# A change to a kernel

A Trainium2 kernel in Tile. Each change is traced through the code before it is run; then its result is given, and at the end why.

## The inputs

From the reference program:

~~~python
D_MODEL = 1024
BATCH = 1
SEQ = 1024
DEPTH = 1
RWKV_WIDTH = D_MODEL // 2
RWKV_HEAD = 64
RWKV_HEADS = RWKV_WIDTH // RWKV_HEAD
DECAY_LORA = 64
AAA_LORA = 64
GATE_LORA = 128
LNX_EPS = 64e-5
DECAY_SCALE = math.exp(-0.5)
SSM_WIDTH = D_MODEL // 2
SSM_GROUP = 16
SSM_GROUPS = SSM_WIDTH // SSM_GROUP
SSM_STATE = 64
D_FF = 4 * D_MODEL
NORM_EPS = 1e-6
SHIFT_COLS = 3 * RWKV_WIDTH + DECAY_LORA + AAA_LORA + GATE_LORA
IN_COLS = SHIFT_COLS + SSM_WIDTH + 2 * D_MODEL
kernel_name = "rwkv7_s5_gated_hybrid"
_first_inputs = setup_inputs
_narrow_inputs = setup_inputs
~~~

The reference program's inputs, by name, type and shape:

~~~text
x: float32 [1, 1024, 1024]
norm1_g: float32 [1, 1024]
w_in: float32 [1, 1024, 4352]
mu_shift: float32 [1, 1792]
k_k: float32 [1, 512]
k_a: float32 [1, 512]
r_k: float32 [1, 8, 64]
w0: float32 [1, 512]
w_decay_up: float32 [1, 64, 512]
a0: float32 [1, 512]
w_aaa_up: float32 [1, 64, 512]
w_gate_up: float32 [1, 128, 512]
lnx_w: float32 [1, 512]
lnx_b: float32 [1, 512]
w_rwkv_proj: float32 [1, 512, 1024]
a_re: float32 [1, 32, 64]
a_im: float32 [1, 32, 64]
log_dt: float32 [1, 32]
b_re: float32 [1, 32, 64, 16]
b_im: float32 [1, 32, 64, 16]
c_re: float32 [1, 32, 16, 64]
c_im: float32 [1, 32, 16, 64]
d_skip: float32 [1, 512]
w_glu: float32 [1, 512, 2048]
b_glu: float32 [1, 2048]
w_out: float32 [1, 1024, 1024]
norm2_g: float32 [1, 1024]
w_ff_up: float32 [1, 1024, 4096]
w_ff_down: float32 [1, 4096, 1024]
norm_f_g: float32 [1024]
~~~

## The kernel

This version passes the check below.

~~~python
import math
from contextlib import ExitStack
import numpy as np
import concourse.bass as bass
import concourse.tile as tile
from concourse import mybir
from concourse._compat import with_exitstack
F32 = mybir.dt.float32
F32R = mybir.dt.float32r
I32 = mybir.dt.int32
AF = mybir.ActivationFunctionType
ALU = mybir.AluOpType
PSUM = bass.MemoryType.PSUM
DRAM = bass.MemoryType.DRAM
DEC = math.exp(-0.5)
MAGIC = 12582912.0
CST = {}
_o = 0
for _n, _w in (("ident", 128), ("bones", 128), ("cmat", 128), ("mAL", 128), ("mLO", 128),
               ("mG2", 64), ("mscan", 520), ("bones2", 2), ("ones", 1), ("mhalf", 8)):
    CST[_n] = (_o, _w)
    _o += _w
NCST = _o
COL = {}
_o = 0
for _n, _w in (("g1", 8), ("mu", 14), ("kk", 4), ("ka", 4), ("rk", 4), ("w0", 4), ("a0", 4),
               ("lnw", 4), ("lnb", 4), ("bglu", 16), ("g2", 8), ("gf", 8)):
    COL[_n] = (_o, _w)
    _o += _w
NCOL = _o
def shape_consts():
    c = np.zeros((128, NCST), np.float32)
    def put(n, a):
        o, w = CST[n]
        c[:, o:o + w] = a
    p = np.arange(128)
    h, t = (p // 64)[:, None], (p % 64)[:, None]
    s, i = (p // 64)[None], (p % 64)[None]
    put("ident", np.eye(128))
    put("bones", h == s)
    put("cmat", np.eye(128) - (h == s) / 64.0)
    put("mAL", (h != s) & (i < t))
    put("mLO", np.where((h == s) & (i < t), np.where(t // 32 == i // 32, -1.0, 1.0), 0.0))
    put("mG2", t <= np.arange(64)[None])
    m = np.ones(520)
    m[::65] = 0
    put("mscan", m[None])
    put("bones2", h == np.arange(2)[None])
    put("ones", 1.0)
    put("mhalf", -0.5)
    return c
def two_pi_parts():
    x = 2 * math.pi
    parts = []
    for _ in range(4):
        e = math.floor(math.log2(abs(x)))
        q = 2.0 ** (e - 9)
        v = math.floor(x / q) * q
        parts.append(v)
        x -= v
    return parts
@with_exitstack
def trunk(ctx, tc, A):
    nc = tc.nc
    PE, V, S, G, SY = nc.tensor, nc.vector, nc.scalar, nc.gpsimd, nc.sync
    def pool(name, bufs=1, space=None, c=None):
        kw = {} if space is None else {"space": space}
        return (c or ctx).enter_context(tc.tile_pool(name=name, bufs=bufs, **kw))
    cp = pool("const")
    wp = pool("wt", 2)
    dr = pool("scratch", 1, DRAM)
    ps_mm = pool("ps_mm", 4, PSUM)
    cst = cp.tile([128, NCST], F32, name="cst")
    SY.dma_start(out=cst, in_=A["cst"])
    col = cp.tile([128, NCOL], F32, name="col")
    SY.dma_start(out=col, in_=A["cols"])
    def K(n):
        o, w = CST[n]
        return cst[:, o:o + w]
    def P(n, i):
        o, w = COL[n]
        return col[:, o + i:o + i + 1]
    def PS(n):
        o, w = COL[n]
        return col[:, o:o + w]
    ident = K("ident")
    def ts(e, out, in0, s1, op0, s2=None, op1=None):
        if op1 is None:
            e.tensor_scalar(out=out, in0=in0, scalar1=s1, scalar2=None, op0=op0)
        else:
            e.tensor_scalar(out=out, in0=in0, scalar1=s1, scalar2=s2, op0=op0, op1=op1)
    def tt(out, a, b, op):
        V.tensor_tensor(out=out, in0=a, in1=b, op=op)
    def stt(out, a, s, b, op0, op1):
        V.scalar_tensor_tensor(out=out, in0=a, scalar=s, in1=b, op0=op0, op1=op1)
    def act(out, in_, f, **kw):
        S.activation(out=out, in_=in_, func=f, **kw)
    M_, A_, B_ = ALU.mult, ALU.add, ALU.subtract
    omu = cp.tile([128, 14], F32, name="omu")
    ts(V, omu, PS("mu"), -1.0, M_, 1.0, A_)
    hw0 = cp.tile([128, 4], F32, name="hw0")
    ts(V, hw0, PS("w0"), 0.5, M_)
    ha0 = cp.tile([128, 4], F32, name="ha0")
    ts(V, ha0, PS("a0"), 0.5, M_)
    hka = cp.tile([128, 4], F32, name="hka")
    ts(V, hka, PS("ka"), 0.5, M_)
    ohka = cp.tile([128, 4], F32, name="ohka")
    ts(V, ohka, PS("ka"), -0.5, M_, 1.0, A_)
    hbg = cp.tile([128, 8], F32, name="hbg")
    ts(V, hbg, col[:, COL["bglu"][0] + 8:COL["bglu"][0] + 16], 0.5, M_)
    rs = [cp.tile([128, 512], F32, name=f"rs{h}") for h in range(2)]
    def load_w(src, n):
        raw = wp.tile([128, n], F32, tag="wraw", name="wraw")
        SY.dma_start(out=raw, in_=src)
        hi = wp.tile([128, n], F32R, tag="whi", name="whi")
        act(hi, raw, AF.Copy)
        lo = wp.tile([128, n], F32R, tag="wlo", name="wlo")
        tt(lo, raw, hi.bitcast(F32), B_)
        return hi, lo
    def mmacc(out, w, nk, rhi, rlo, k0=0):
        hi, lo = w
        for k in range(nk):
            a = slice((k0 + k) * 128, (k0 + k) * 128 + 128)
            PE.matmul(out, lhsT=hi[:, a], rhs=rhi(k), start=(k == 0), stop=False)
            PE.matmul(out, lhsT=hi[:, a], rhs=rlo(k), start=False, stop=False)
            PE.matmul(out, lhsT=lo[:, a], rhs=rhi(k), start=False, stop=(k == nk - 1))
    def mmtile(p, tag="mm"):
        return p.tile([128, 512], F32, tag=tag, name=tag)
    def bcast_tok(get, src, n, psd):
        dup = get().rearrange("p (a b c) -> p a b c", a=4, b=n)
        V.tensor_copy(out=dup, in_=src.unsqueeze(3).to_broadcast([128, 4, n, 128 // n]))
        for j in range(4):
            PE.matmul(psd[:, j * 128:j * 128 + 128], lhsT=dup[:, j].rearrange("p a b -> p (a b)"),
                      rhs=ident, start=True, stop=True)
    def token_stat(pool_, psum_pool, tag, sq, rhs, n, scale, shift, op1):
        p = psum_pool.tile([128, 4, n], F32, tag=tag, name="stat")
        for j in range(4):
            PE.matmul(p[:, j, :], lhsT=sq[:, j * 128:j * 128 + 128], rhs=rhs, start=True, stop=True)
        m = pool_.tile([128, 4, n], F32, tag=f"stat{n}", name="statm")
        ts(V, m, p, scale, M_, shift, op1)
        G.tensor_tensor(out=m, in0=m, in1=K("mhalf")[:, 0:4 * n].rearrange("p (a b) -> p a b", b=n),
                        op=ALU.pow)
        return m
    uD = [dr.tile([128, 8, 128], F32, name=f"uD{i}") for i in range(4)]
    sD = [dr.tile([128, 8, 128], F32, name=f"sD{i}") for i in range(4)]
    yD = [dr.tile([128, 1024], F32, name=f"yD{i}") for i in range(4)]
    zD = {(n, i, h): dr.tile([128, 512], F32, name=f"zD{n}{i}{h}")
          for n in ("rm", "km", "vm") for i in range(4) for h in range(2)}
    eD = [[dr.tile([128, 512], F32, name=f"eD{i}{j}") for i in range(4)] for j in range(2)]
    ybD = [dr.tile([128, 1024], F32, name=f"ybD{i}") for i in range(8)]
    win = ctx.enter_context(ExitStack())
    wc_ = pool("wconst", 1, None, win)
    are_a = wc_.tile([128, 3, 16], F32, name="sa")
    SY.dma_start(out=are_a, in_=A["sa"])
    sct = wc_.tile([128, 2, 256], F32, name="sct")
    SY.dma_start(out=sct, in_=A["sc"])
    dskt = wc_.tile([16, 2, 16], F32, name="dskt")
    SY.dma_start(out=dskt, in_=A["dsk"])
    lora = wc_.tile([128, 512], F32, name="lora")
    SY.dma_start(out=lora, in_=A["lora"])
    wgate = wc_.tile([128, 512], F32, name="wgate")
    SY.dma_start(out=wgate, in_=A["wgate"])
    pwr = wc_.tile([128, 16, 9], F32, name="pwr")
    pwi = wc_.tile([128, 16, 9], F32, name="pwi")
    bbr = wc_.tile([128, 16, 16], F32, name="bbr")
    bbi = wc_.tile([128, 16, 16], F32, name="bbi")
    nci = wc_.tile([128, 16, 16], F32, name="nci")
    mag8 = wc_.tile([128, 16], F32, name="mag8")
    ce1 = wc_.tile([128, 16], F32, name="ce1")
    se1 = wc_.tile([128, 16], F32, name="se1")
    with tc.tile_pool(name="s5prep", bufs=1) as sp:
        cnt = [0]
        sbt = sp.tile([128, 2, 256], F32, name="sbt")
        SY.dma_start(out=sbt, in_=A["sb"])
        def nt(shape=(128, 16), dt=F32):
            cnt[0] += 1
            return sp.tile(list(shape), dt, name=f"sp{cnt[0]}")
        def exp_acc(out, x):
            n, r, q = nt(), nt(), nt()
            ts(V, n, x, 1.4426950408889634, M_, MAGIC, A_)
            ts(V, n, n, -MAGIC, A_)
            hi = 0.693359375
            lo = math.log(2.0) - hi
            stt(r, n, -hi, x, M_, A_)
            stt(r, n, -lo, r, M_, A_)
            ts(V, q, r, 1.0 / 5040, M_)
            for d in (720, 120, 24, 6, 2, 1):
                stt(q, q, 1.0 / d, r, A_, M_)
            ts(V, q, q, 1.0, A_)
            ts(V, n, n, -127.0, ALU.max, 127.0, ALU.min)
            b = nt(dt=I32)
            ts(V, b, n, 127.0, A_, 8388608.0, M_)
            tt(out, q, b.bitcast(F32), M_)
        tp = two_pi_parts()
        def sincos(sn, cs, x):
            m, r, v = nt(), nt(), nt()
            ts(V, m, x, 1.0 / (2 * math.pi), M_, MAGIC, A_)
            ts(V, m, m, -MAGIC, A_)
            stt(r, m, -tp[0], x, M_, A_)
            for q in tp[1:]:
                stt(r, m, -q, r, M_, A_)
            ts(V, r, r, 3.1415925, ALU.min, -3.1415925, ALU.max)
            act(sn, r, AF.Sin)
            ts(V, v, r, -1.0, M_)
            tt(v, v, r, ALU.min)
            ts(V, v, v, math.pi / 2, A_)
            act(cs, v, AF.Sin)
        are, aim, dt, x1, th, mag, sn, cs = [nt() for _ in range(8)]
        exp_acc(dt, are_a[:, 2, :])
        ts(V, are, are_a[:, 0, :], -1e-4, ALU.min)
        V.tensor_copy(out=aim, in_=are_a[:, 1, :])
        tt(x1, dt, are, M_)
        exp_acc(mag, x1)
        tt(th, dt, aim, M_)
        sincos(sn, cs, th)
        th8 = nt()
        ts(V, th8, th, 8.0, M_)
        sincos(se1, ce1, th8)
        tt(mag8, mag, mag, M_)
        tt(mag8, mag8, mag8, M_)
        tt(mag8, mag8, mag8, M_)
        V.memset(pwr[:, :, 0:1], 1.0)
        V.memset(pwi[:, :, 0:1], 0.0)
        abr, abi = pwr[:, :, 1], pwi[:, :, 1]
        tt(abr, mag, cs, M_)
        tt(abi, mag, sn, M_)
        t1, t2 = nt(), nt()
        for k in range(2, 9):
            tt(t1, abr, pwr[:, :, k - 1], M_)
            tt(t2, abi, pwi[:, :, k - 1], M_)
            tt(pwr[:, :, k], t1, t2, B_)
            tt(t1, abr, pwi[:, :, k - 1], M_)
            tt(t2, abi, pwr[:, :, k - 1], M_)
            tt(pwi[:, :, k], t1, t2, A_)
        den, nr, cr, ci = nt(), nt(), nt(), nt()
        tt(t1, are, are, M_)
        tt(t2, aim, aim, M_)
        tt(den, t1, t2, A_)
        V.reciprocal(out=den, in_=den)
        ts(V, nr, abr, -1.0, A_)
        tt(t1, nr, are, M_)
        tt(t2, abi, aim, M_)
        tt(cr, t1, t2, A_)
        tt(cr, cr, den, M_)
        tt(t1, abi, are, M_)
        tt(t2, nr, aim, M_)
        tt(ci, t1, t2, B_)
        tt(ci, ci, den, M_)
        br = sbt[:, 0].rearrange("p (a b) -> p a b", b=16)
        bi = sbt[:, 1].rearrange("p (a b) -> p a b", b=16)
        crb = cr.unsqueeze(2).to_broadcast([128, 16, 16])
        cib = ci.unsqueeze(2).to_broadcast([128, 16, 16])
        u1 = nt((128, 16, 16))
        tt(bbr, br, crb, M_)
        tt(u1, bi, cib, M_)
        tt(bbr, bbr, u1, B_)
        tt(bbi, bi, crb, M_)
        tt(u1, br, cib, M_)
        tt(bbi, bbi, u1, A_)
        ts(V, nci.rearrange("p a b -> p (a b)"), sct[:, 1], -1.0, M_)
        ce, se, xx, yy = [nt((128, 16, 128)) for _ in range(4)]
        V.memset(ce[:, :, 0:1], 1.0)
        V.memset(se[:, :, 0:1], 0.0)
        V.tensor_copy(out=ce[:, :, 1], in_=ce1)
        V.tensor_copy(out=se[:, :, 1], in_=se1)
        k = 1
        while k < 127:
            n = min(k, 127 - k)
            d = slice(k + 1, k + 1 + n)
            o = slice(1, 1 + n)
            ck = ce[:, :, k:k + 1].to_broadcast([128, 16, n])
            sk = se[:, :, k:k + 1].to_broadcast([128, 16, n])
            x, y = xx[:, :, 0:n], yy[:, :, 0:n]
            tt(x, ck, ce[:, :, o], M_)
            tt(y, sk, se[:, :, o], M_)
            tt(ce[:, :, d], x, y, B_)
            tt(x, ck, se[:, :, o], M_)
            tt(y, sk, ce[:, :, o], M_)
            tt(se[:, :, d], x, y, A_)
            k += n
        for i in range(4):
            SY.dma_start(out=eD[0][i], in_=ce[:, 4 * i:4 * i + 4, :].rearrange("p a b -> p (a b)"))
            SY.dma_start(out=eD[1][i], in_=se[:, 4 * i:4 * i + 4, :].rearrange("p a b -> p (a b)"))
    crr = sct[:, 0].rearrange("p (a b) -> p a b", b=16)
    cii = sct[:, 1].rearrange("p (a b) -> p a b", b=16)
    ps_sm = pool("ps_sm", 4, PSUM, win)
    s2p = pool("s2", 16, None, win)
    w1 = pool("w1", 1, None, win)
    w2 = pool("w2", 2, None, win)
    def s2(dt=F32):
        return s2p.tile([128, 512], dt, tag="s2", name="s2")
    def wdup():
        return w1.tile([128, 512], F32, tag="dup", name="dup")
    def sm(shape=(128, 512)):
        return ps_sm.tile(list(shape), F32, tag="sm", name="sm")
    carry = w1.tile([128, 14], F32, name="carry")
    abd = w1.tile([128, 8, 128], F32, name="abd")
    rbd = w1.tile([128, 8, 128], F32, name="rbd")
    BK = w1.tile([128, 8, 2, 64], F32, name="BK")
    G.memset(abd, 0.0)
    G.memset(rbd, 0.0)
    swp = w1.tile([128, 8, 65], F32, name="swp")
    G.memset(swp[:, :, 0:1], 0.0)
    Bt, Tbd, SC = [], [], []
    for i in range(2):
        b = w1.tile([128, 8, 3, 128], F32, name=f"Bt{i}")
        Bt.append(b)
        t = w1.tile([128, 8, 128], F32, name=f"Tbd{i}")
        G.memset(t, 0.0)
        Tbd.append(t)
    for i in range(4):
        SC.append(w1.tile([128, 64], F32, name=f"SC{i}"))
    def make_xg(h, xp, get, want_norm):
        hi, lo = [], []
        acc = w1.tile([128, 512], F32, tag="xacc", name="xacc") if want_norm else None
        for k in range(8):
            x = xp.tile([128, 512], F32, tag="xraw", name="xraw")
            SY.dma_start(out=x, in_=A["xT"][k, :, h * 512:h * 512 + 512])
            a, b = get(F32R), get(F32R)
            act(a, x, AF.Copy, scale=P("g1", k))
            stt(b, x, P("g1", k), a.bitcast(F32), M_, B_)
            hi.append(a)
            lo.append(b)
            if want_norm:
                if k == 0:
                    act(acc, x, AF.Square)
                else:
                    act(x, x, AF.Square)
                    tt(acc, acc, x, A_)
        return hi, lo, acc
    def norm_rstd(acc, out, p, get, pp, tag):
        m = token_stat(p, pp, tag, acc, K("ones"), 1, 1.0 / 1024, 1e-6, A_)
        pb = pp.tile([128, 512], F32, tag=tag, name="rsb")
        bcast_tok(get, m, 1, pb)
        S.copy(out=out, in_=pb)
    xg = {}
    def zcol(ct, h):
        hi, lo = xg[h]
        w = load_w(A["w_in"][ct], 1024)
        p = mmtile(ps_mm)
        mmacc(p, w, 8, lambda k: hi[k], lambda k: lo[k])
        return p
    def zmix(ct, h, out):
        p = zcol(ct, h)
        z = w2.tile([128, 513], F32, tag="z", name="z")
        tt(z[:, 1:513], p, rs[h], M_)
        if h == 0:
            G.memset(z[:, 0:1], 0.0)
            G.tensor_copy(out=carry[:, ct:ct + 1], in_=z[:, 512:513])
        else:
            G.tensor_copy(out=z[:, 0:1], in_=carry[:, ct:ct + 1])
        act(out, z[:, 1:513], AF.Copy, scale=omu[:, ct:ct + 1])
        stt(out, z[:, 0:512], P("mu", ct), out, M_, A_)
    la, sg = {}, {}
    def z_lora(h):
        la[h] = w2.tile([128, 512], F32, tag="la", name="la")
        zmix(12, h, la[h])
        act(la[h][0:64], la[h][0:64], AF.Tanh)
        sg[h] = w2.tile([128, 512], F32, tag="sg", name="sg")
        zmix(13, h, sg[h])
        act(sg[h], sg[h], AF.Tanh, scale=0.5)
        ts(V, sg[h], sg[h], 0.5, M_, 0.5, A_)
    def z_hp(hp, h):
        for n, ct in (("rm", hp), ("km", 4 + hp), ("vm", 8 + hp)):
            t = w2.tile([128, 512], F32, tag="zo", name="zo")
            zmix(ct, h, t)
            SY.dma_start(out=zD[n, hp, h], in_=t)
    def z_u(i, h):
        p = zcol(14 + i, h)
        ut = w2.tile([128, 8, 64], F32, tag="z", name="ut")
        tt(ut, p.rearrange("p (c s) -> p s c", s=8), rs[h].rearrange("p (c s) -> p s c", s=8), M_)
        G.dma_start(out=uD[i][:, :, h * 64:h * 64 + 64], in_=ut)
    lo64, hi64 = slice(0, 64), slice(64, 128)
    halves = ((lo64, 0), (hi64, 1))
    class U:
        pass
    def stage1(hp, h, slot):
        u = U()
        u.hp, u.h, u.slot = hp, h, slot
        rkv = []
        for n in ("km", "rm", "vm"):
            t = w1.tile([128, 512], F32, tag=n, name=n)
            SY.dma_start(out=t, in_=zD[n, hp, h])
            rkv.append(t)
        k, r, v = rkv
        cs = slice(hp * 128, hp * 128 + 128)
        B = Bt[slot]
        def c8(t):
            return t.rearrange("p (c i) -> p c i", i=64)
        pw, pa = sm(), sm()
        PE.matmul(pw, lhsT=lora[0:64, cs], rhs=la[h][0:64], start=True, stop=True)
        PE.matmul(pa, lhsT=lora[64:128, cs], rhs=la[h][64:128], start=True, stop=True)
        act(swp[:, :, 1:65], c8(pw), AF.Tanh, scale=0.5, bias=hw0[:, hp:hp + 1])
        ts(V, swp[:, :, 1:65], swp[:, :, 1:65], 0.5, M_, 0.5, A_)
        Wi = w1.tile([128, 8, 65], F32, tag="Wi", name="Wi")
        V.tensor_tensor_scan(out=Wi.rearrange("p a b -> p (a b)"), data0=K("mscan"),
                             data1=swp.rearrange("p a b -> p (a b)"), initial=0.0, op0=M_, op1=A_)
        Wp = w1.tile([128, 8, 65], F32, tag="Wp", name="Wp")
        act(Wp, Wi, AF.Exp, scale=-DEC)
        act(Wi, Wi, AF.Exp, scale=DEC)
        u.WC = w2.tile([128, 8], F32, tag="WC", name="WC")
        S.copy(out=u.WC, in_=Wp[:, :, 64])
        a = w1.tile([128, 512], F32, tag="a", name="a")
        act(a, pa, AF.Tanh, scale=0.5, bias=ha0[:, hp:hp + 1])
        km = w1.tile([128, 512], F32, tag="kmod", name="kmod")
        act(km, a, AF.Identity, scale=hka[:, hp:hp + 1], bias=ohka[:, hp:hp + 1])
        act(a, a, AF.Copy, scale=0.5, bias=0.5)
        sq = w1.tile([128, 512], F32, tag="sq", name="sq")
        act(sq, k, AF.Square, scale=P("kk", hp))
        m = token_stat(w2, ps_sm, "sm", sq, K("bones2"), 2, 1.0, 1e-24, ALU.max)
        pi = sm()
        bcast_tok(wdup, m, 2, pi)
        kkn = w1.tile([128, 512], F32, tag="kkn", name="kkn")
        stt(kkn, k, P("kk", hp), pi, M_, M_)
        tt(km, k, km, M_)
        tt(a, kkn, a, M_)
        rk = w1.tile([128, 512], F32, tag="sq", name="rk")
        stt(rk, r, P("rk", hp), km, M_, M_)
        for x, w, o in ((kkn, Wp, 0), (a, Wi, 1), (km, Wi, 1), (r, Wp, 1)):
            tt(c8(x), w[:, :, o:o + 64], c8(x), M_)
        for s, q in halves:
            S.copy(out=abd[s, :, q * 64:q * 64 + 64], in_=c8(kkn)[s])
        for s, q in halves:
            S.copy(out=BK[s, :, q, :], in_=c8(a)[s])
            S.copy(out=BK[s, :, 1 - q, :], in_=c8(km)[s])
        for s, q in halves:
            S.copy(out=rbd[s, :, q * 64:q * 64 + 64], in_=c8(r)[s])
            S.copy(out=B[s, :, 2 * q, 0:64], in_=c8(r)[s])
            tt(B[s, :, 2 * q, 64:128], ident[s, q * 64:q * 64 + 64].unsqueeze(1).to_broadcast([64, 8, 64]),
               u.WC[s].unsqueeze(2).to_broadcast([64, 8, 64]), M_)
        pbn = sm()
        PE.matmul(pbn, lhsT=K("bones"), rhs=rk, start=True, stop=True)
        u.bv = w2.tile([128, 512], F32, tag="bv", name="bv")
        tt(u.bv, pbn, v, M_)
        u.St = w2.tile([128, 8, 128], F32, tag="St", name="St")
        pv = sm((128, 8, 64))
        for c in range(8):
            PE.matmul(pv[0:64, c, :], lhsT=v[:, c * 64:c * 64 + 64], rhs=ident[:, 64:128], start=True, stop=True)
            PE.matmul(pv[64:128, c, :], lhsT=v[:, c * 64:c * 64 + 64], rhs=ident[:, 0:64], start=True, stop=True)
        S.copy(out=u.St[0:64, :, 64:128], in_=pv[0:64])
        S.copy(out=u.St[64:128, :, 0:64], in_=pv[64:128])
        for s, q in halves:
            d = u.St[s, 0, q * 64:q * 64 + 64]
            if h == 0:
                G.memset(d, 0.0)
            else:
                S.copy(out=d, in_=SC[hp][s])
        u.AL = w2.tile([128, 8, 128], F32, tag="AL", name="AL")
        u.LO = w2.tile([128, 8, 128], F32, tag="LO", name="LO")
        def mk(n, w=128):
            return K(n).unsqueeze(1).to_broadcast([128, 4, w])
        for b in range(2):
            b4 = slice(4 * b, 4 * b + 4)
            g1 = sm((128, 4, 128))
            for c in range(4):
                PE.matmul(g1[:, c, :], lhsT=abd[:, 4 * b + c, :],
                          rhs=BK[:, 4 * b + c].rearrange("p a b -> p (a b)"), start=True, stop=True)
            tt(u.LO[:, b4, :], g1, mk("mLO"), M_)
            tt(u.AL[:, b4, :], g1, mk("mAL"), M_)
            ta = sm((128, 4, 128))
            for c in range(4):
                PE.transpose(ta[:, c, :], abd[:, 4 * b + c, :], ident)
            for s, q in halves:
                S.copy(out=u.AL[s, b4, q * 64:q * 64 + 64], in_=ta[s, :, q * 64:q * 64 + 64])
        for s4 in range(4):
            p0 = s4 * 32
            SY.dma_start(out=LD[slot][s4].rearrange("c t i -> t c i"), in_=u.LO[p0:p0 + 32, :, p0:p0 + 32])
        for b in range(2):
            b4 = slice(4 * b, 4 * b + 4)
            g2 = sm((128, 4, 2, 64))
            for c in range(4):
                PE.matmul(g2[:, c].rearrange("p a b -> p (a b)"),
                          lhsT=BK[:, 4 * b + c].rearrange("p a b -> p (a b)"),
                          rhs=rbd[:, 4 * b + c, :], start=True, stop=True)
            for s, q in halves:
                mm_ = K("mG2")[s].unsqueeze(1).unsqueeze(1).to_broadcast([64, 4, 2, 64])
                tt(B[s, b4, 1 - q:3 - q, 0:64], g2[s], mm_, M_)
        wc = u.WC.unsqueeze(2).to_broadcast([128, 8, 128])
        bkf = BK.rearrange("p c a b -> p c (a b)")
        tt(bkf, bkf, wc, M_)
        for b in range(2):
            b4 = slice(4 * b, 4 * b + 4)
            tb = sm((128, 4, 2, 64))
            for c in range(4):
                PE.transpose(tb[:, c].rearrange("p a b -> p (a b)"), bkf[:, 4 * b + c, :], ident)
            for s, q in halves:
                S.copy(out=B[s, b4, 1 - q:3 - q, 64:128], in_=tb[s])
        return u
    LD = [[dr.tile([8, 32, 32], F32, name=f"LD{i}{j}") for j in range(4)] for i in range(2)]
    TD = [[dr.tile([8, 32, 32], F32, name=f"TD{i}{j}") for j in range(4)] for i in range(2)]
    def inverse(us):
        n = 32 * len(us)
        Mt = w1.tile([64, 32, 32], F32, tag="Mt", name="Mt")
        tmp = w1.tile([64, 256], F32, tag="Mtmp", name="Mtmp")
        for i, u in enumerate(us):
            for s4 in range(4):
                p0 = i * 32 + s4 * 8
                SY.dma_start(out=Mt[p0:p0 + 8], in_=LD[u.slot][s4])
        for i in range(1, 31):
            m = 31 - i
            tv = tmp[:, 0:m * i].rearrange("p (a b) -> p a b", b=i)
            lo_ = Mt[:, i + 1:32, i:i + 1].to_broadcast([64, m, i])
            ti = Mt[:, i:i + 1, 0:i].to_broadcast([64, m, i])
            tt(tv, lo_, ti, M_)
            tt(Mt[:, i + 1:32, 0:i], Mt[:, i + 1:32, 0:i], tv, A_)
        mf = Mt.rearrange("p a b -> p (a b)")
        V.memset(mf[:, 0:1024:33], 1.0)
        for i, u in enumerate(us):
            for s4 in range(4):
                p0 = i * 32 + s4 * 8
                SY.dma_start(out=TD[u.slot][s4], in_=Mt[p0:p0 + 8])
                q0 = s4 * 32
                SY.dma_start(out=Tbd[u.slot][q0:q0 + 32, :, q0:q0 + 32],
                            in_=TD[u.slot][s4].rearrange("c t i -> t c i"))
    def stage2(u):
        hp, h, B, T = u.hp, u.h, Bt[u.slot], Tbd[u.slot]
        py = sm()
        for b in range(2):
            b4 = slice(4 * b, 4 * b + 4)
            pp = sm((128, 4, 128))
            for c in range(4):
                PE.matmul(pp[:, c, :], lhsT=T[:, 4 * b + c, :], rhs=B[:, 4 * b + c, 1, :], start=True, stop=True)
            P1 = w1.tile([128, 4, 128], F32, tag="P1", name="P1")
            S.copy(out=P1, in_=pp)
            pq = sm((128, 4, 128))
            for c in range(4):
                PE.matmul(pq[:, c, :], lhsT=u.LO[:, 4 * b + c, :], rhs=P1[:, c, :], start=True, stop=True)
            tt(P1, P1, pq, B_)
            px = sm((128, 4, 128))
            for c in range(4):
                PE.matmul(px[:, c, :], lhsT=T[:, 4 * b + c, :], rhs=P1[:, c, :], start=True, stop=True)
            X = w1.tile([128, 4, 128], F32, tag="X", name="X")
            S.copy(out=X, in_=px)
            Z = []
            for s, q in halves:
                po = sm((128, 4, 128))
                for c in range(4):
                    PE.matmul(po[:, c, :], lhsT=u.AL[s, 4 * b + c, :], rhs=X[s, c, :], start=True, stop=True)
                z = w1.tile([128, 4, 128], F32, tag=f"Z{q}", name=f"Z{q}")
                tt(z, B[:, b4, 2 * q, :], po, B_)
                Z.append(z)
            for c in range(4):
                cc = 4 * b + c
                psn = sm((128, 64))
                for s, q in halves:
                    PE.matmul(psn[s], lhsT=Z[q][:, c, 64:128], rhs=u.St[:, cc, q * 64:q * 64 + 64],
                              start=True, stop=True)
                for s, q in halves:
                    dst = u.St[s, cc + 1, q * 64:q * 64 + 64] if cc < 7 else SC[hp][s]
                    S.copy(out=dst, in_=psn[s])
                for s, q in halves:
                    PE.matmul(py[s, cc * 64:cc * 64 + 64], lhsT=u.St[:, cc, q * 64:q * 64 + 64],
                              rhs=Z[q][:, c, 0:64], start=True, stop=True)
        ysb = w1.tile([128, 512], F32, tag="sq", name="ysb")
        S.copy(out=ysb, in_=py)
        pc = sm()
        PE.matmul(pc, lhsT=K("cmat"), rhs=ysb, start=True, stop=True)
        act(ysb, pc, AF.Square)
        yc = w1.tile([128, 512], F32, tag="kkn", name="yc")
        act(yc, pc, AF.Copy, scale=P("lnw", hp))
        m = token_stat(w2, ps_sm, "sm", ysb, K("bones2"), 2, 1.0 / 64, 64e-5, A_)
        pr = sm()
        bcast_tok(wdup, m, 2, pr)
        tt(yc, yc, pr, M_)
        stt(yc, yc, P("lnb", hp), u.bv, A_, A_)
        pg = sm()
        PE.matmul(pg, lhsT=wgate[:, hp * 128:hp * 128 + 128], rhs=sg[h], start=True, stop=True)
        tt(yc, yc, pg, M_)
        G.dma_start(out=yD[hp][:, h * 512:h * 512 + 512], in_=yc)
    def s5(qd):
        js = slice(4 * qd, 4 * qd + 4)
        def v4(t):
            return t.rearrange("p (j a b) -> p j a b", j=4, b=16)
        def v3(t):
            return t.rearrange("p (j a) -> p j a", j=4)
        def pb(t, k0):
            return t[:, js, k0:k0 + 8].unsqueeze(3).to_broadcast([128, 4, 8, 16])
        def xb(t):
            return t[:, js, :].unsqueeze(2).to_broadcast([128, 4, 8, 16])
        ug = []
        for g2 in range(2):
            t = s2()
            for q in range(8):
                SY.dma_start(out=v3(t)[q * 16:q * 16 + 16],
                             in_=uD[qd].rearrange("(j g c) s k -> g s c j k", g=2, c=16)[g2, 7 - q])
            ug.append(v3(t))
        Wr, Wm, Cr, Cm, t1 = s2(), s2(), s2(), s2(), s2()
        tt(v4(Wr), pb(pwr, 0), xb(bbr), M_)
        tt(v4(t1), pb(pwi, 0), xb(bbi), M_)
        tt(Wr, Wr, t1, B_)
        tt(v4(Wm), pb(pwr, 0), xb(bbi), M_)
        tt(v4(t1), pb(pwi, 0), xb(bbr), M_)
        tt(Wm, Wm, t1, A_)
        tt(v4(Cr), pb(pwr, 1), xb(crr), M_)
        tt(v4(t1), pb(pwi, 1), xb(cii), M_)
        tt(Cr, Cr, t1, B_)
        tt(v4(Cm), pb(pwi, 1), xb(crr), M_)
        tt(v4(t1), pb(pwr, 1), xb(cii), M_)
        stt(Cm, Cm, -1.0, t1, M_, B_)
        vl = []
        for W in (Wr, Wm):
            p = sm((128, 4, 128))
            for j in range(4):
                PE.transpose(p[:, j, :], v3(W)[:, j, :], ident)
            t = s2()
            S.copy(out=t, in_=p.rearrange("p a b -> p (a b)"))
            vl.append(v3(t))
        toep = []
        for s, g2 in halves:
            p = sm((128, 4, 128))
            for j in range(4):
                jj = 4 * qd + j
                PE.matmul(p[0:16, j, 0:16], lhsT=bbr[s, jj, :], rhs=crr[s, jj, :], start=True, stop=False)
                PE.matmul(p[0:16, j, 0:16], lhsT=bbi[s, jj, :], rhs=nci[s, jj, :], start=False, stop=True)
                PE.matmul(p[0:16, j, 16:128], lhsT=bbr[s, jj, :], rhs=v3(Cr)[s, j, 0:112], start=True, stop=False)
                PE.matmul(p[0:16, j, 16:128], lhsT=bbi[s, jj, :], rhs=v3(Cm)[s, j, 0:112], start=False, stop=True)
            st = s2()
            S.copy(out=st[0:16], in_=p[0:16].rearrange("p a b -> p (a b)"))
            td = w2.tile([16, 4, 16], F32, tag="td", name="td")
            tt(td, ident[0:16, 0:16].unsqueeze(1).to_broadcast([16, 4, 16]),
               dskt[:, g2, js].unsqueeze(2).to_broadcast([16, 4, 16]), M_)
            tt(v3(st)[0:16, :, 0:16], v3(st)[0:16, :, 0:16], td, A_)
            t = s2()
            G.memset(t, 0.0)
            for q in range(8):
                SY.dma_start(out=v3(t)[q * 16:q * 16 + 16, :, (7 - q) * 16:128],
                             in_=v3(st)[0:16, :, 0:(q + 1) * 16])
            toep.append(v3(t))
        ce_, se_ = s2(), s2()
        SY.dma_start(out=ce_, in_=eD[0][qd])
        SY.dma_start(out=se_, in_=eD[1][qd])
        ce, se = v3(ce_), v3(se_)
        pv = []
        for i in range(2):
            p = sm((128, 4, 128))
            for j in range(4):
                for s, g2 in halves:
                    PE.matmul(p[s, j, :], lhsT=vl[i][:, j, g2 * 64:g2 * 64 + 64], rhs=ug[g2][:, j, :],
                              start=True, stop=True)
            pv.append(p)
        hr, hm, tc_ = s2(), s2(), s2()
        tt(v3(hr), ce, pv[0], M_)
        tt(v3(tc_), se, pv[1], M_)
        tt(hr, hr, tc_, A_)
        tt(v3(hm), ce, pv[1], M_)
        tt(v3(tc_), se, pv[0], M_)
        tt(hm, hm, tc_, B_)
        for t in (hr, hm):
            for j in range(4):
                V.tensor_tensor_scan(out=v3(t)[:, j, :], data0=mag8[:, 4 * qd + j:4 * qd + j + 1].to_broadcast([128, 128]),
                                     data1=v3(t)[:, j, :], initial=0.0, op0=M_, op1=A_)
        Xr, Xm = s2(), s2()
        n = slice(0, 127)
        d = slice(1, 128)
        hr3, hm3, tc3 = v3(hr), v3(hm), v3(tc_)
        for X, a, b, op in ((Xr, hr3, hm3, B_), (Xm, hm3, hr3, A_)):
            V.memset(v3(X)[:, :, 0:1], 0.0)
            tt(v3(X)[:, :, d], ce[:, :, n], a[:, :, n], M_)
            tt(tc3[:, :, n], se[:, :, n], b[:, :, n], M_)
            tt(v3(X)[:, :, d], v3(X)[:, :, d], tc3[:, :, n], op)
        for s, g2 in halves:
            p = sm((128, 4, 128))
            for j in range(4):
                PE.matmul(p[:, j, :], lhsT=toep[g2][:, j, :], rhs=ug[g2][:, j, :], start=True, stop=False)
                PE.matmul(p[:, j, :], lhsT=v3(Cr)[s, j, :], rhs=v3(Xr)[s, j, :], start=False, stop=False)
                PE.matmul(p[:, j, :], lhsT=v3(Cm)[s, j, :], rhs=v3(Xm)[s, j, :], start=False, stop=True)
            ys = s2()
            act(ys, p.rearrange("p a b -> p (a b)"), AF.Gelu)
            for q in range(8):
                SY.dma_start(out=sD[qd].rearrange("(j g c) s k -> g s c j k", g=2, c=16)[g2, q],
                             in_=v3(ys)[q * 16:q * 16 + 16])
    def glu():
        sh, sl = {}, {}
        for h in range(2):
            for k in range(4):
                raw = w2.tile([128, 8, 64], F32, tag="z", name="sraw")
                SY.dma_start(out=raw, in_=sD[k][:, :, h * 64:h * 64 + 64])
                rv = raw.rearrange("p s c -> p c s")
                a, b = s2(F32R), s2(F32R)
                av = a.rearrange("p (c s) -> p c s", s=8)
                bv = b.rearrange("p (c s) -> p c s", s=8)
                act(av, rv, AF.Copy)
                tt(bv, rv, av.bitcast(F32), B_)
                sh[k, h], sl[k, h] = a, b
        for m in range(8):
            wa = load_w(A["w_glu"][m], 512)
            wb = load_w(A["w_glu"][8 + m], 512)
            for h in range(2):
                pa, pb = mmtile(ps_mm), mmtile(ps_mm)
                mmacc(pb, wb, 4, lambda k: sh[k, h], lambda k: sl[k, h])
                mmacc(pa, wa, 4, lambda k: sh[k, h], lambda k: sl[k, h])
                g = w2.tile([128, 512], F32, tag="z", name="gg")
                act(g, pb, AF.Tanh, scale=0.5, bias=hbg[:, m:m + 1])
                act(g, g, AF.Copy, scale=0.5, bias=0.5)
                stt(g, pa, P("bglu", m), g, A_, M_)
                G.dma_start(out=ybD[m][:, h * 512:h * 512 + 512], in_=g)
    def rwkv(pr, h):
        us = [stage1(2 * pr + i, h, i) for i in range(2)]
        inverse(us)
        for u in us:
            stage2(u)
    def zprep(h):
        hi, lo, acc = make_xg(h, w2, s2, True)
        xg[h] = (hi, lo)
        norm_rstd(acc, rs[h], w1, wdup, ps_sm, "sm")
        z_lora(h)
    zprep(0)
    z_hp(0, 0)
    z_hp(1, 0)
    rwkv(0, 0)
    z_hp(2, 0)
    z_hp(3, 0)
    rwkv(1, 0)
    for i in range(4):
        z_u(i, 0)
    zprep(1)
    for hp in range(4):
        z_hp(hp, 1)
    rwkv(0, 1)
    for i in range(4):
        z_u(i, 1)
    rwkv(1, 1)
    for qd in range(4):
        s5(qd)
    glu()
    win.close()
    mg = ctx.enter_context(ExitStack())
    ps2 = pool("ps2", 4, PSUM, mg)
    kx = pool("kx", 32, None, mg)
    m1 = pool("m1", 1, None, mg)
    m2 = pool("m2", 2, None, mg)
    def kxt(dt=F32R):
        return kx.tile([128, 512], dt, tag="kx", name="kx")
    for h in range(2):
        hi, lo, _ = make_xg(h, m2, kxt, False)
        xg[h] = (hi, lo)
    yh, yl = {}, {}
    for hp in range(4):
        for h in range(2):
            raw = m2.tile([128, 512], F32, tag="xraw", name="yraw")
            SY.dma_start(out=raw, in_=yD[hp][:, h * 512:h * 512 + 512])
            yh[hp, h] = m1.tile([128, 512], F32R, tag="y", bufs=16, name=f"yh{hp}{h}")
            act(yh[hp, h], raw, AF.Copy)
            yl[hp, h] = m1.tile([128, 512], F32R, tag="y", bufs=16, name=f"yl{hp}{h}")
            tt(yl[hp, h], raw, yh[hp, h].bitcast(F32), B_)
    mh, ml = {}, {}
    for m in range(8):
        wa = load_w(A["w_in"][18 + m], 1024)
        th = {}
        for h in range(2):
            p = mmtile(ps_mm)
            mmacc(p, wa, 8, lambda k: xg[h][0][k], lambda k: xg[h][1][k])
            t = m2.tile([128, 512], F32, tag="tha", name="tha")
            tt(t, p, rs[h], M_)
            act(t, t, AF.Tanh, scale=0.5)
            th[0, h] = t
        wb = load_w(A["w_in"][26 + m], 1024)
        for h in range(2):
            p = mmtile(ps_mm)
            mmacc(p, wb, 8, lambda k: xg[h][0][k], lambda k: xg[h][1][k])
            t = m2.tile([128, 512], F32, tag="thb", name="thb")
            tt(t, p, rs[h], M_)
            act(t, t, AF.Tanh, scale=0.5)
            yb = m2.tile([128, 512], F32, tag="xraw", name="yb")
            SY.dma_start(out=yb, in_=ybD[m][:, h * 512:h * 512 + 512])
            stt(t, t, 1.0, yb, A_, M_)
            th[1, h] = t
        wpj = load_w(A["w_proj"][m], 512)
        for h in range(2):
            p = mmtile(ps_mm)
            mmacc(p, wpj, 4, lambda k: yh[k, h], lambda k: yl[k, h])
            t = th[0, h]
            stt(t, t, 1.0, p, A_, M_)
            tt(t, t, th[1, h], A_)
            mh[m, h] = m1.tile([128, 512], F32R, name=f"mh{m}{h}")
            act(mh[m, h], t, AF.Copy, scale=0.5)
            ml[m, h] = m1.tile([128, 512], F32R, name=f"ml{m}{h}")
            stt(ml[m, h], t, 0.5, mh[m, h].bitcast(F32), M_, B_)
    x2D = [dr.tile([128, 1024], F32, name=f"x2D{i}") for i in range(8)]
    acc2 = [m1.tile([128, 512], F32, tag="y", bufs=16, name=f"acc2{h}") for h in range(2)]
    for m in range(8):
        w = load_w(A["w_out"][m], 1024)
        for h in range(2):
            p = mmtile(ps_mm)
            mmacc(p, w, 8, lambda k: mh[k, h], lambda k: ml[k, h])
            x = m2.tile([128, 512], F32, tag="xraw", name="xraw2")
            SY.dma_start(out=x, in_=A["xT"][m, :, h * 512:h * 512 + 512])
            tt(x, x, p, A_)
            G.dma_start(out=x2D[m][:, h * 512:h * 512 + 512], in_=x)
            if m == 0:
                act(acc2[h], x, AF.Square)
            else:
                sq = m2.tile([128, 512], F32, tag="tha", name="sq2")
                act(sq, x, AF.Square)
                tt(acc2[h], acc2[h], sq, A_)
    for h in range(2):
        norm_rstd(acc2[h], rs[h], m1, lambda: kxt(F32), ps2, "b")
    mg.close()
    ff = ctx.enter_context(ExitStack())
    ps3 = pool("ps3", 4, PSUM, ff)
    f1 = pool("f1", 1, None, ff)
    f2 = pool("f2", 2, None, ff)
    fh = pool("fh", 6, None, ff)
    ya = {}
    x2h, x2l = {}, {}
    for m in range(8):
        for h in range(2):
            t = f1.tile([128, 512], F32, name=f"y{m}{h}")
            SY.dma_start(out=t, in_=x2D[m][:, h * 512:h * 512 + 512])
            ya[m, h] = t
            x2h[m, h] = f1.tile([128, 512], F32R, name=f"xh{m}{h}")
            act(x2h[m, h], t, AF.Copy, scale=P("g2", m))
            x2l[m, h] = f1.tile([128, 512], F32R, name=f"xl{m}{h}")
            stt(x2l[m, h], t, P("g2", m), x2h[m, h].bitcast(F32), M_, B_)
    def up(g):
        hid = []
        for i in range(4):
            w = load_w(A["w_up"][4 * g + i], 1024)
            hh = fh.tile([128, 1024], F32R, tag="hh", name="hh")
            hl = fh.tile([128, 1024], F32R, tag="hl", name="hl")
            for h in range(2):
                p = mmtile(ps_mm)
                mmacc(p, w, 8, lambda k: x2h[k, h], lambda k: x2l[k, h])
                r = f2.tile([128, 512], F32, tag="r", name="r")
                act(r, p, AF.Relu)
                tt(r, r, rs[h], M_)
                tt(r, r, r, M_)
                s = slice(h * 512, h * 512 + 512)
                act(hh[:, s], r, AF.Copy)
                tt(hl[:, s], r, hh[:, s].bitcast(F32), B_)
            hid.append((hh, hl))
        return hid
    def down(g, hid):
        for mp in range(4):
            w = load_w(A["w_dn"][g, mp], 1024)
            for mi in range(2):
                m = 2 * mp + mi
                for h in range(2):
                    s = slice(h * 512, h * 512 + 512)
                    p = mmtile(ps3, "b")
                    mmacc(p, w, 4, lambda k: hid[k][0][:, s], lambda k: hid[k][1][:, s], k0=4 * mi)
                    tt(ya[m, h], ya[m, h], p, A_)
    for g in range(8):
        hid = up(g)
        down(g, hid)
    for h in range(2):
        acc = f1.tile([128, 512], F32, tag="facc", name="facc")
        for m in range(8):
            if m == 0:
                act(acc, ya[m, h], AF.Square)
            else:
                sq = f2.tile([128, 512], F32, tag="r", name="sq3")
                act(sq, ya[m, h], AF.Square)
                tt(acc, acc, sq, A_)
        rf = f1.tile([128, 512], F32, tag="rf", name="rf")
        norm_rstd(acc, rf, f1, lambda: f2.tile([128, 512], F32, tag="r", name="dup"), ps3, "b")
        for m in range(8):
            stt(ya[m, h], ya[m, h], P("gf", m), rf, M_, M_)
            SY.dma_start(out=A["outT"][m, :, h * 512:h * 512 + 512], in_=ya[m, h])
def _pack_k(w, nt):
    k, n = w.shape
    return np.ascontiguousarray(
        w.reshape(k // 128, 128, nt, n // nt).transpose(2, 1, 0, 3)).reshape(nt, 128, -1)
def _cols(v):
    return v.reshape(-1, 128).T
def layout(inp):
    g = {k: np.asarray(v) for k, v in inp.items()}
    L = {k: (v if k == "norm_f_g" else v[0]) for k, v in g.items()}
    a = {}
    a["xT"] = np.ascontiguousarray(L["x"].T).reshape(8, 128, 1024)
    a["w_in"] = _pack_k(L["w_in"], 34)
    a["w_glu"] = _pack_k(L["w_glu"], 16)
    a["w_proj"] = _pack_k(L["w_rwkv_proj"], 8)
    a["w_out"] = _pack_k(L["w_out"], 8)
    a["w_up"] = _pack_k(L["w_ff_up"], 32)
    a["w_dn"] = np.ascontiguousarray(
        L["w_ff_down"].reshape(8, 4, 128, 4, 2, 128).transpose(0, 3, 2, 4, 1, 5)).reshape(8, 4, 128, 1024)
    a["cst"] = shape_consts()
    a["cols"] = np.concatenate([_cols(L[n].reshape(-1)) for n in (
        "norm1_g", "mu_shift", "k_k", "k_a", "r_k", "w0", "a0", "lnx_w", "lnx_b", "b_glu",
        "norm2_g", "norm_f_g")], axis=1)
    a["lora"] = np.concatenate([L["w_decay_up"], L["w_aaa_up"]], axis=0)
    a["wgate"] = L["w_gate_up"]
    def st(v):
        return v.reshape(16, 2, 64).transpose(1, 2, 0).reshape(128, 16)
    a["sa"] = np.stack([st(L["a_re"]), st(L["a_im"]),
                        st(np.repeat(L["log_dt"][:, None], 64, axis=1))], axis=1)
    def st3(v):
        return v.reshape(16, 2, 64, 16).transpose(1, 2, 0, 3).reshape(128, 256)
    a["sb"] = np.stack([st3(L["b_re"]), st3(L["b_im"])], axis=1)
    a["sc"] = np.stack([st3(L["c_re"].transpose(0, 2, 1)), st3(L["c_im"].transpose(0, 2, 1))], axis=1)
    a["dsk"] = L["d_skip"].reshape(16, 2, 16).transpose(2, 1, 0)
    return {k: np.ascontiguousarray(v) for k, v in a.items()}
def build(arrays):
    import concourse.bacc as bacc
    nc = bacc.Bacc("TRN2", target_bir_lowering=False, num_devices=1)
    args = {n: nc.dram_tensor(f"in_{n}", v.shape, F32, kind="ExternalInput").ap() for n, v in arrays.items()}
    args["outT"] = nc.dram_tensor("outT", (8, 128, 1024), F32, kind="ExternalOutput").ap()
    with tile.TileContext(nc) as tc:
        trunk(tc, args)
    return nc
def kernel(**inputs):
    from concourse.bass_utils import run_bass_kernel_spmd
    arrays = layout(inputs)
    nc = build(arrays)
    r = run_bass_kernel_spmd(nc, [{f"in_{n}": v for n, v in arrays.items()}], core_ids=[0])
    out = r.results[0]["outT"].reshape(1024, 1024).T
    return np.ascontiguousarray(out)[None]
~~~

## The check

Each version is built for the chip and then run in the instruction-level simulator with its race detector on. The run must end, and the outputs must be finite and agree with the reference within bounds. A version can fail by a data race, a semaphore race, a deadlock, NaN or inf, wrong values, a read of memory that it has not written, or a refusal by the build. The simulator fills memory that was never written with NaN and refuses most reads of bytes that still belong to an earlier tile. Tile gives a tile its slot at its first write; tiles of one tag take their slots in the order in which the code first writes them, while other ready work may be reordered; a deadlock over slots is found when the kernel is built. The race detector takes semaphore waits and drains, with what follows from them, as order. Queue order serves between TensorE's matmuls and transposes, except in the row-tile case below; on another engine it does not order a compute instruction's write after an earlier compute instruction's read, whatever the distance. It also counts as data races, when nothing orders them, two engines on one PSUM bank and 32-partition quadrant, reads included; two matmuls from different row tiles of one tiling mode into one bank and quadrant; and two Pool instructions in which different Q7 cores both read or both write the same 16 partitions, the cores being counted from each operand's start partition. A wait on an engine's compute instruction covers its earlier compute instructions. Most reads of SBUF or PSUM bytes last written under another tensor's name are refused, padding included.

## Change 1, to the kernel above

~~~diff
--- before.py
+++ after.py
@@ -702,7 +702,7 @@
     def zprep(h):
         hi, lo, acc = make_xg(h, w2, s2, True)
         xg[h] = (hi, lo)
-        norm_rstd(acc, rs[h], w1, wdup, ps_sm, "sm")
+        norm_rstd(acc, rs[h], w1, s2, ps_mm, "mm")
         z_lora(h)
     zprep(0)
     z_hp(0, 0)
~~~

### Trace

1. One hunk, in `zprep`, the call `norm_rstd(acc, rs[h], w1, s2, ps_mm, "mm")`.
- `get` changes from `wdup` (pool `w1`, tag "dup", one slot) to `s2` (pool `s2p`, tag "s2", 16 slots). This is the `dup` tile of `bcast_tok`.
- `pp` and `tag` change from `ps_sm`/"sm" to `ps_mm`/"mm" (4 slots). These hold `stat` [128,4,1] and `rsb` [128,512].
- No shape, index or engine changes.

2. PSUM side. `token_stat` takes `psum_pool.tile([128, 4, n], F32, tag=tag)` with n=1, 16 bytes per partition, padded to one bank. `rsb` is 2 KiB, one bank, the same as `mmtile`. Tag "mm" stays at 4 banks and `ps_sm` stays at 4 through `sm()`, 8 in total. No growth.

3. Can "mm" run out of slots? `stat` is written by four matmuls and read by `ts(V, m, p, ...)`, then free. `rsb` is written by `bcast_tok` and read by `S.copy(out=out, in_=pb)`. In write order, `stat` is first, `rsb` second, and the `zcol(12, 0)` tile third. Later `zcol` tiles wait on `rs[h]`, but `stat` and `rsb` take their slots before them. For h=1 the earlier "mm" tiles belong to `z_u(i, 0)`, freed by `tt(ut, ..., rs[0])`, and `rs[0]` exists by then. All these matmuls carry `start=True, stop=True` into disjoint columns, so no open accumulation is disturbed. This side holds.

4. SBUF side: the count on tag "s2". `s2p = pool("s2", 16, None, win)` gives 16 slots. `zprep` calls `make_xg(h, w2, s2, True)`, whose loop runs `a, b = get(F32R), get(F32R)` for k in range(8).
- k=0: tiles 1, 2. k=1: tiles 3, 4.
- k=4: tiles 9, 10.
- k=7: tiles 15, 16.
All 16 slots are taken, and they are stored as `xg[h] = (hi, lo)`.

5. The new tile. `bcast_tok` runs `dup = get().rearrange(...)` and then `V.tensor_copy(out=dup, ...)`. With `get = s2` this is the 17th tile of the tag. The code writes it after the 16 tiles, so it is first written after them. Its source `m` also comes from `acc`, which sums `Square` of each `x`. It needs a slot that one of `hi[k]`, `lo[k]` gives back.

6. When is one given back? A tile is released after all its accessors. `zcol` reads them with `mmacc(p, w, 8, lambda k: hi[k], lambda k: lo[k])`, so every `zcol(ct, 0)` reads all 16 tiles. The calls for h=0 are ct=12, 13 (`z_lora`), 0, 4, 8, 1, 5, 9, then 2, 6, 10, 3, 7, 11 (`z_hp`), then 14 to 17 (`z_u`): 18 calls. `hi[0]` is free only after `zcol(17, 0)` has read it.

7. Can those 18 calls run without `rs[0]`? Each writes one "mm" tile. Its only reader is `tt(z[:, 1:513], p, rs[h], M_)` in `zmix` or `tt(ut, p..., rs[h]..., M_)` in `z_u`. Both need `rs[0]`.
- In write order, `rsb` gets its first write from `PE.matmul(psd[...], lhsT=dup[:, j]...)`, which reads `dup`. The `zcol(12, 0)` tile is later in tag "mm", so it cannot be first written before `rsb`. No `zcol` starts.
- Even without that ordering, four slots would let at most ct=12, 13, 0, 4 run. The fifth would wait for a slot that only a reader of `rs[0]` frees. 18 exceeds 4.

8. The cycle. `dup` waits for an "s2" slot. The slot waits for `zcol(17, 0)`. That call waits for `rsb` and for "mm" slots freed through `rs[0]`. `rs[0]` comes from `S.copy(out=out, in_=pb)`, `pb` comes from matmuls on `dup`, and the loop closes at `dup`. No reordering of ready work breaks it. The earlier version escaped because `wdup` drew from its own tag in `w1`.

9. The later call `norm_rstd(acc2[h], rs[h], m1, lambda: kxt(F32), ps2, "b")` also draws from the pool of `xg` tiles. There the 32 "kx" tiles have had their last reads in the `mh`/`ml` loop, which uses the old `rs`. That call has no cycle, and it does not excuse the new one.

10. Remaining checks. `s2()` defaults to F32 with shape [128,512], the same as `wdup`, so the VectorE write and the TensorE `lhsT` read are legal. All of `dup` is written before it is read. Tag "dup" is still used by `stage1` and `stage2`, so SBUF totals are unchanged. `zprep(1)` has the same 16+1 pattern but lies behind the first stall.

11. Weighing. The only fault found is the slot cycle of step 8, certain on every schedule and met in `zprep(0)`. No race, unwritten read or space fault comes ahead of it. A deadlock over slots is found when the kernel is built. The version should fail there as a deadlock, at the `tensor_copy` into `dup`.

Verdict before the run: it deadlocks (chance of passing: 2 in 100).

### Result

The version deadlocked.

~~~text
DeadlockException: Deadlock detected!
Tile td_5001 (needed by I-5002, InstTensorTensor from kernel.py::93) is waiting for a slot of tag 'td' (without tag= or offset=, a tile's tag is its name) of pool 'w2' (bufs=2); all of that tag's slots are held by td_4793, td_4825.
Tile wraw_663 (needed by I-664, InstDMACopy from kernel.py::114) is waiting for a slot of tag 'wraw' (without tag= or offset=, a tile's tag is its name) of pool 'wt' (bufs=2); all of that tag's slots are held by wraw_585, wraw_624.
Tile whi_587 (needed by I-588, InstActivation from kernel.py::97) is waiting for a slot of tag 'whi' (without tag= or offset=, a tile's tag is its name) of pool 'wt' (bufs=2); all of that tag's slots are held by whi_508, whi_547.
Tile s2_498 (needed by I-499, InstTensorCopy from kernel.py::131) is waiting for a slot of tag 's2' (without tag= or offset=, a tile's tag is its name) of pool 's2' (bufs=16); all of that tag's slots are held by s2_428, s2_429, s2_435, s2_436, s2_443, s2_444, s2_451, s2_452, s2_459, s2_460, s2_467, s2_468, s2_475, s2_476, s2_483, s2_484.
Tile xraw_2598 (needed by I-2599, InstDMACopy from kernel.py::318) is waiting for a slot of tag 'xraw' (without tag= or offset=, a tile's tag is its name) of pool 'w2' (bufs=2); all of that tag's slots are held by xraw_2583, xraw_2590.
If the tiles on a line above must be live at the same time, raise bufs= for their tag or give some of them another tag.
  line 905, in kernel: nc = build(arrays)
  line 899, in build: with tile.TileContext(nc) as tc:
~~~

## Trying a fix

Steps 4 to 8 found this fault: s2_498 at line 131 is the `dup` write, and the 16 holders s2_428 to s2_484 are the `hi`/`lo` tiles. The td, wraw, whi and xraw lines name other waiting tags. Only the `s2` argument is undone; the PSUM move stays.

~~~diff
--- before.py
+++ after.py
@@ -703,5 +703,5 @@
         hi, lo, acc = make_xg(h, w2, s2, True)
         xg[h] = (hi, lo)
-        norm_rstd(acc, rs[h], w1, s2, ps_mm, "mm")
+        norm_rstd(acc, rs[h], w1, wdup, ps_mm, "mm")
         z_lora(h)
     zprep(0)
~~~

`dup` again has its own slot, so `rs[h]` no longer waits for the 16 `xg` tiles. A seventeenth "s2" slot would cost 2 KiB of a nearly full SBUF; this patch adds no space. The new risk is the kept PSUM move: `stat` and `rsb` now share four "mm" slots with `zcol`, but both precede the tiles that need `rs[h]`, and earlier tiles need only finished statistics. No second fault is seen. Chance of passing: 95 in 100.

The patched version passed the check.

The run bears out the cause and the forecast: with `wdup` the slot cycle is gone, and the two calls of `zprep` pass with `stat` and `rsb` in "mm"; the patched version was not run on a chip. The patch cures the fault. It gives up half of the change, the move of `dup` to tag "s2". "Nearly full SBUF" was never tested, as no run tried a seventeenth slot.

## Why change 1 failed

The rule that decides the case is Tile's, as the check states it: a tile takes its slot at its first write, and tiles of one tag are first written in code order. A slot returns only after the last access of its holder. Here the holders' last reads depend, through `rs[0]`, on the tile that is waiting. Before the change, `dup` came from `wdup`, with a tag of its own in `w1`, so the full "s2" tag could not hold it up.

On a chip. The build stops while the instructions are being ordered, so no program exists and nothing reaches a chip.

The trace in hindsight. The forecast before the run was right. Steps 4 and 5 decided it by the count, and steps 6 to 8 closed the cycle; these steps hold. The count of 18 `zcol` calls for h=0 recomputes as 2 + 6 + 6 + 4. The patched version keeps `ps_mm, "mm"`, which bears out steps 2 and 3 for this check. The pattern in `zprep(1)`, noted in step 10, was not tested alone, since the build stopped on the cycle in `zprep(0)`.

To carry over. When a change moves a scratch tile onto a shared pool tag, count the tiles of that tag still live at its first write against `bufs`. If the tag is full, check whether the last access of every holder depends, directly or through another wait for a slot, on what the new tile produces.
